# Expert choice in the PEER routing: index decoding and expert lookup done for two heads at a time

A Trainium2 kernel in Tile, reviewed for correctness before it was run.

## The reference

~~~python
import jax, jax.numpy as jnp
from jax import lax
import numpy as np
D_MODEL = 1024
BATCH = 1
SEQ = 512
DEPTH = 1
GRID_W = 64
CTX_LEN = 256
N_HEADS = 16
Q_RANK = 256
KV_RANK = 128
NOPE_DIM = 64
ROPE_DIM = 32
V_DIM = 64
ROPE_THETA = 10000.0
Q_BLOCK = 128
ATTN_SCALE = (NOPE_DIM + ROPE_DIM) ** -0.5
CONV_CH = D_MODEL
CONV_WIDTH = 31
CONV_HALF = CONV_WIDTH // 2
P_HEADS = 8
N_KEYS = 128
N_EXPERTS = N_KEYS * N_KEYS
P_DK = 256
P_TOPK = 16
P_CHUNK = 128
EPS = 1e-6
OFF_Q = 0
OFF_KV = Q_RANK
OFF_CONV = Q_RANK + KV_RANK + ROPE_DIM
OFF_GATE = OFF_CONV + 2 * CONV_CH
N_IN = OFF_GATE + 2 * D_MODEL
kernel_name = "hybrid_mla_conformer_peer_dit_layer"
def rms_norm(x, g):
    xf = x.astype(jnp.float32)
    y = xf * lax.rsqrt(jnp.mean(xf * xf, axis=-1, keepdims=True) + EPS)
    return (y * g.astype(jnp.float32)).astype(x.dtype)
def layer_norm(x, g, b):
    xf = x.astype(jnp.float32)
    mu = jnp.mean(xf, axis=-1, keepdims=True)
    var = jnp.mean(jnp.square(xf - mu), axis=-1, keepdims=True)
    y = (xf - mu) * lax.rsqrt(var + EPS) * g.astype(jnp.float32) + b.astype(jnp.float32)
    return y.astype(x.dtype)
def modulate(h, shift, scale):
    return h * (1 + scale) + shift
def axial_rope_tables(n_tok):
    rows = n_tok // GRID_W
    r = jnp.repeat(jnp.arange(rows, dtype=jnp.int32), GRID_W)
    col = jnp.tile(jnp.arange(GRID_W, dtype=jnp.int32), rows)
    n_freq = ROPE_DIM // 4
    freq = ROPE_THETA ** (-jnp.arange(n_freq, dtype=jnp.float32) / n_freq)
    ang = jnp.stack([r[:, None] * freq, col[:, None] * freq], axis=1)
    return jnp.cos(ang), jnp.sin(ang)
def apply_rope(x, cos, sin):
    shp = x.shape
    xr = x.reshape(shp[:-1] + (2, 2, ROPE_DIM // 4)).astype(jnp.float32)
    extra = x.ndim - 3
    c = cos.reshape(cos.shape[:1] + (1,) * extra + cos.shape[1:])
    s = sin.reshape(sin.shape[:1] + (1,) * extra + sin.shape[1:])
    x1, x2 = xr[..., 0, :], xr[..., 1, :]
    out = jnp.stack([x1 * c - x2 * s, x2 * c + x1 * s], axis=-2)
    return out.reshape(shp).astype(x.dtype)
def mla_queries(cq, q_norm_g, w_uq):
    b, n, _ = cq.shape
    q = (rms_norm(cq, q_norm_g) @ w_uq).reshape(b, n, N_HEADS, NOPE_DIM + ROPE_DIM)
    return q[..., :NOPE_DIM], q[..., NOPE_DIM:]
def mla_keys(kvr, kv_norm_g, w_ukv):
    b, n, _ = kvr.shape
    c_kv = rms_norm(kvr[..., :KV_RANK], kv_norm_g)
    kv = (c_kv @ w_ukv).reshape(b, n, N_HEADS, NOPE_DIM + V_DIM)
    return kv[..., :NOPE_DIM], kvr[..., KV_RANK:], kv[..., NOPE_DIM:]
def attend(qn, qr, kn, kr, v):
    s = jnp.einsum('bqhd,bkhd->bhqk', qn, kn) + jnp.einsum('bqhd,bkd->bhqk', qr, kr)
    p = jax.nn.softmax(s.astype(jnp.float32) * ATTN_SCALE, axis=-1).astype(v.dtype)
    return jnp.einsum('bhqk,bkhd->bqhd', p, v)
def attend_blocked(qn, qr, kn, kr, v):
    b, n = qn.shape[:2]
    nb = n // Q_BLOCK
    blk = lambda t: jnp.moveaxis(t.reshape((b, nb, Q_BLOCK) + t.shape[2:]), 1, 0)
    out = lax.map(lambda qs: attend(qs[0], qs[1], kn, kr, v), (blk(qn), blk(qr)))
    return jnp.moveaxis(out, 0, 1).reshape(b, n, N_HEADS, V_DIM)
def conformer_conv(u, conv_w, conv_b, ln_g, ln_b, w_pw):
    a, g = jnp.split(u, 2, axis=-1)
    y = a * jax.nn.sigmoid(g)
    y = lax.conv_general_dilated(y, conv_w[:, None, :], window_strides=(1,),
                                 padding=[(CONV_HALF, CONV_HALF)],
                                 dimension_numbers=('NWC', 'WIO', 'NWC'),
                                 feature_group_count=CONV_CH) + conv_b
    y = jax.nn.silu(layer_norm(y, ln_g, ln_b))
    return y @ w_pw
def merge_branches(u, attn_heads, conv_w, conv_b, ln_g, ln_b, w_pw, w_o_mla, w_out):
    b, n = attn_heads.shape[:2]
    y_a = attn_heads.reshape(b, n, N_HEADS * V_DIM) @ w_o_mla
    y_c = conformer_conv(u[..., OFF_CONV:OFF_GATE], conv_w, conv_b, ln_g, ln_b, w_pw)
    g = jax.nn.sigmoid(u[..., OFF_GATE:])
    return (g[..., :D_MODEL] * y_a + g[..., D_MODEL:] * y_c) @ w_out
def peer_ffn(h, w_pq, sub_keys, u_tab, v_tab):
    shp = h.shape
    toks = h.reshape(-1, P_CHUNK, D_MODEL)
    def chunk(xc):
        q = (xc @ w_pq).reshape(P_CHUNK, P_HEADS, 2, P_DK // 2)
        s = jnp.einsum('thpd,hpkd->thpk', q, sub_keys)
        s_top, i_top = lax.top_k(s, P_TOPK)
        cand = s_top[..., 0, :, None] + s_top[..., 1, None, :]
        best, ci = lax.top_k(cand.reshape(P_CHUNK, P_HEADS, P_TOPK * P_TOPK), P_TOPK)
        e1 = jnp.take_along_axis(i_top[..., 0, :], ci // P_TOPK, axis=-1)
        e2 = jnp.take_along_axis(i_top[..., 1, :], ci % P_TOPK, axis=-1)
        expert = e1 * N_KEYS + e2
        gate = jax.nn.softmax(best.astype(jnp.float32), axis=-1).astype(xc.dtype)
        act = jax.nn.gelu(jnp.einsum('thkd,td->thk', u_tab[expert], xc), approximate=False)
        return jnp.einsum('thk,thkd->td', gate * act, v_tab[expert])
    return lax.map(chunk, toks).reshape(shp)
def setup_inputs(seed: int = 0) -> dict:
    key = jax.random.key(seed)
    ks = jax.random.split(key, 30)
    nrm = lambda k, s, sc: jax.random.normal(k, s, jnp.float32) * sc
    D = D_MODEL
    return {
        "x": nrm(ks[0], (BATCH, SEQ, D), 1.0),
        "c": nrm(ks[1], (BATCH, D), 1.0),
        "ctx": nrm(ks[2], (BATCH, CTX_LEN, D), 1.0),
        "c_ctx": nrm(ks[3], (D,), 1.0),
        "w_mod": nrm(ks[4], (DEPTH, D, 6 * D), 0.5 * D ** -0.5),
        "b_mod": nrm(ks[5], (DEPTH, 6 * D), 0.01),
        "norm1_g": 1.0 + nrm(ks[6], (DEPTH, D), 0.02),
        "norm2_g": 1.0 + nrm(ks[7], (DEPTH, D), 0.02),
        "w_in": nrm(ks[8], (DEPTH, D, N_IN), D ** -0.5),
        "q_norm_g": 1.0 + nrm(ks[9], (DEPTH, Q_RANK), 0.02),
        "w_uq": nrm(ks[10], (DEPTH, Q_RANK, N_HEADS * (NOPE_DIM + ROPE_DIM)), Q_RANK ** -0.5),
        "kv_norm_g": 1.0 + nrm(ks[11], (DEPTH, KV_RANK), 0.02),
        "w_ukv": nrm(ks[12], (DEPTH, KV_RANK, N_HEADS * (NOPE_DIM + V_DIM)), KV_RANK ** -0.5),
        "w_o_mla": nrm(ks[13], (DEPTH, N_HEADS * V_DIM, D), (N_HEADS * V_DIM) ** -0.5),
        "conv_w": nrm(ks[14], (DEPTH, CONV_WIDTH, CONV_CH), CONV_WIDTH ** -0.5),
        "conv_b": nrm(ks[15], (DEPTH, CONV_CH), 0.01),
        "conv_ln_g": 1.0 + nrm(ks[16], (DEPTH, CONV_CH), 0.02),
        "conv_ln_b": nrm(ks[17], (DEPTH, CONV_CH), 0.01),
        "w_pw": nrm(ks[18], (DEPTH, CONV_CH, D), CONV_CH ** -0.5),
        "w_out": nrm(ks[19], (DEPTH, D, D), D ** -0.5),
        "w_pq": nrm(ks[20], (DEPTH, D, P_HEADS * P_DK), D ** -0.5),
        "sub_keys": nrm(ks[21], (DEPTH, P_HEADS, 2, N_KEYS, P_DK // 2), (P_DK // 2) ** -0.5),
        "u_experts": nrm(ks[22], (DEPTH, N_EXPERTS, D), D ** -0.5),
        "v_experts": nrm(ks[23], (DEPTH, N_EXPERTS, D), 1.0),
        "final_g": 1.0 + nrm(ks[24], (D,), 0.02),
    }
def reference(x, c, ctx, c_ctx, w_mod, b_mod, norm1_g, norm2_g, w_in, q_norm_g, w_uq,
              kv_norm_g, w_ukv, w_o_mla, conv_w, conv_b, conv_ln_g, conv_ln_b, w_pw,
              w_out, w_pq, sub_keys, u_experts, v_experts, final_g):
    n_lat = x.shape[1]
    cos, sin = axial_rope_tables(n_lat)
    for l in range(DEPTH):
        last = l == DEPTH - 1
        mod_lat = (jax.nn.silu(c) @ w_mod[l] + b_mod[l])[:, None, :]
        mod_ctx = jax.nn.silu(c_ctx) @ w_mod[l] + b_mod[l]
        sh1, sc1, g1, sh2, sc2, g2 = jnp.split(mod_lat, 6, axis=-1)
        csh1, csc1, cg1, csh2, csc2, cg2 = jnp.split(mod_ctx, 6, axis=-1)
        h = modulate(rms_norm(x, norm1_g[l]), sh1, sc1)
        u = h @ w_in[l]
        qn, qr = mla_queries(u[..., OFF_Q:OFF_KV], q_norm_g[l], w_uq[l])
        qr = apply_rope(qr, cos, sin)
        kn_l, kr_l, v_l = mla_keys(u[..., OFF_KV:OFF_CONV], kv_norm_g[l], w_ukv[l])
        kr_l = apply_rope(kr_l, cos, sin)
        hc = modulate(rms_norm(ctx, norm1_g[l]), csh1, csc1)
        if last:
            uc = hc @ w_in[l][:, OFF_KV:OFF_CONV]
            kvr_c = uc
        else:
            uc = hc @ w_in[l]
            kvr_c = uc[..., OFF_KV:OFF_CONV]
        kn_c, kr_c, v_c = mla_keys(kvr_c, kv_norm_g[l], w_ukv[l])
        kn = jnp.concatenate([kn_l, kn_c], axis=1)
        kr = jnp.concatenate([kr_l, kr_c], axis=1)
        vv = jnp.concatenate([v_l, v_c], axis=1)
        attn_lat = attend_blocked(qn, qr, kn, kr, vv)
        x = x + g1 * merge_branches(u, attn_lat, conv_w[l], conv_b[l], conv_ln_g[l],
                                    conv_ln_b[l], w_pw[l], w_o_mla[l], w_out[l])
        if not last:
            qn_c, qr_c = mla_queries(uc[..., OFF_Q:OFF_KV], q_norm_g[l], w_uq[l])
            attn_c = attend(qn_c, qr_c, kn_c, kr_c, v_c)
            ctx = ctx + cg1 * merge_branches(uc, attn_c, conv_w[l], conv_b[l], conv_ln_g[l],
                                             conv_ln_b[l], w_pw[l], w_o_mla[l], w_out[l])
        h2 = modulate(rms_norm(x, norm2_g[l]), sh2, sc2)
        x = x + g2 * peer_ffn(h2, w_pq[l], sub_keys[l], u_experts[l], v_experts[l])
        if not last:
            hc2 = modulate(rms_norm(ctx, norm2_g[l]), csh2, csc2)
            ctx = ctx + cg2 * peer_ffn(hc2, w_pq[l], sub_keys[l], u_experts[l], v_experts[l])
    return rms_norm(x, final_g)
_drawn_inputs = setup_inputs
def setup_inputs(seed=0):
    import zlib
    import numpy as np
    out = dict(_drawn_inputs(seed))
    spreads = {}
    factors = {'ctx': 3.87,
     'norm1_g': 6.29,
     'q_norm_g': 8.0,
     'kv_norm_g': 8.0,
     'conv_b': 39.854,
     'conv_ln_g': 30.17,
     'conv_ln_b': 52.531,
     'final_g': 7.959,
     'norm2_g': 4.624}
    for name, (base, spread) in spreads.items():
        noise = np.random.default_rng([zlib.crc32(name.encode()), seed]).standard_normal(out[name].shape)
        drawn = base * np.exp(spread * noise) if base else spread * noise
        out[name] = __import__('jax').numpy.asarray(drawn.astype(out[name].dtype))
    for name, factor in factors.items():
        out[name] = (out[name] * factor).astype(out[name].dtype)
    return out
~~~

## The kernel before

This version passed the check below.

Parts that the change does not touch are left out, as marked.

~~~python
from contextlib import ExitStack
import numpy as np
import concourse.bass as bass
import concourse.tile as tile
from concourse import mybir
from concourse._compat import with_exitstack
F32 = mybir.dt.float32
BF16 = mybir.dt.bfloat16
F32R = mybir.dt.float32r
I32 = mybir.dt.int32
U32 = mybir.dt.uint32
AF = mybir.ActivationFunctionType
ALU = mybir.AluOpType
AX = mybir.AxisListType
PSUM = bass.MemoryType.PSUM
P = 128
D = 1024
KC = 8
SEQ = 512
CTX = 256
NKV = SEQ + CTX
NT = SEQ // P
NH = 16
NOPE = 64
ROPE = 32
HD = NOPE + ROPE
QR = 256
KVR = 128
W = 31
HALF = W // 2
PH = 8
TOPK = 16
NSLOT = PH * TOPK
EPS = 1e-6
SCALE = HD ** -0.5
NEG = -3.0e38
NCAND = 3 * TOPK + (TOPK - 3) * 4
RAW, PARTS, GPB, PTB, DPARTS = 3, 6, 6, 2, 4
RATE = dict(attn=3.5, first=0.01, merge=6, out=2, route=6, scatter=0.4, dense=4.1)
GP = 1
PSTEP, MODSTEP = 4, 2
PIECES, POFF = 1, 1
QPOS = (0, 0, 0)
GATES, GOFF, GSTEP = 4, 3, 6
LATE, N0, NU = 6, 0, 48
GROUPS = [[0, 1], [2, 3]]
GT = 2 * P
TB = 16
CB = 8
KEPT = (12,)
@with_exitstack
def tile_layer(ctx, tc, a, out):
    nc = tc.nc
    te, ve, se, ge, sy = nc.tensor, nc.vector, nc.scalar, nc.gpsimd, nc.sync
    consts = ctx.enter_context(tc.tile_pool(name="consts", bufs=1))
    dram = ctx.enter_context(tc.tile_pool(name="dram", bufs=1, space=bass.MemoryType.DRAM))
    wp = ctx.enter_context(tc.tile_pool(name="wp", bufs=1))
    k4 = ctx.enter_context(tc.tile_pool(name="k4", bufs=14))
    sp = ctx.enter_context(tc.tile_pool(name="sp", bufs=1))
    early = ctx.enter_context(ExitStack())
    ep = early.enter_context(tc.tile_pool(name="ep", bufs=1, side="right"))
    psA = ctx.enter_context(tc.tile_pool(name="psA", bufs=2, space=PSUM))
    psB = ctx.enter_context(tc.tile_pool(name="psB", bufs=2, space=PSUM))
    psV = ctx.enter_context(tc.tile_pool(name="psV", bufs=1, space=PSUM))
    def ps2():
        return psA.tile([P, 1024], F32, name="ps2")
    def ps1():
        return psB.tile([P, 512], F32, name="ps1")
    def big(name, dt=F32):
        return k4.tile([P, D], dt, name=name, tag="k4")
    turn = {"split": False, "w": -1}
    def wtile(name):
        turn["w"] = 0 if turn["split"] else (turn["w"] + 1) % (RAW + PARTS)
        if turn["w"] < RAW:
            return wp.tile([P, D], F32, name=name, tag="w", bufs=RAW)
        return wp.tile([P, D], F32, name=name, tag="wp", bufs=PARTS)
# ... lines 77 to 81 left out
    def parts(raw):
        return two(raw, lambda: wp.tile([P, D], F32R, name="wp", tag="wp", bufs=PARTS))
# ... lines 84 to 87 left out
    def at(x, *i):
        return tuple(t[(slice(None),) + i] for t in x)
    def mm3(o, w, x, start, stop):
        if len(w) == 1:
# ... lines 92 to 96 left out
    ident = consts.tile([P, P], F32)
    sy.dma_start(ident, a["ident"])
    cols = consts.tile([P, 44], F32)
    sy.dma_start(cols, a["cols"])
    n1g, cvb, lng, lnb = (cols[:, 8 * i:8 * i + 8] for i in range(4))
    qng, kvg = cols[:, 32:34], cols[:, 34:35]
    ve.tensor_scalar(qng, qng, SCALE, None, op0=ALU.mult)
    eps_t = consts.tile([P, 1], F32)
    ve.memset(eps_t, EPS)
    ones = consts.tile([P, P], F32)
    ve.memset(ones, 1.0)
    hb = [ep.tile([P, KC, GT], F32, name=f"hb{i}") for i in range(2)]
    hh = tuple(t.bitcast(F32R) for t in hb)
    ckvT = ep.tile([P, NKV], F32)
    KT = [[ep.tile([P if j else HD, NKV], F32, name=f"KT{i}{j}") for j in range(2)] for i in range(2)]
    rows = dram.tile([4, D], F32, name="rows")
    x1d = dram.tile([NT, P, D], F32, name="x1d")
    hTd = dram.tile([P, KC, GT], F32, name="hTd")
    yd = dram.tile([P, KC, GT], F32, name="yd")
    G1R, B2R, A2R, G2R = range(4)
    A1 = consts.tile([P, 2, KC], F32)
    B1 = consts.tile([P, 2, KC], F32)
    A2 = consts.tile([P, KC], F32)
    B2 = consts.tile([P, KC], F32)
    rope = consts.tile([P, NT, 2, 4, 8], F32)
    ccz = consts.tile([P, KC, 32], F32)
    def rstd_of(ss, n, tag="rs"):
        r = sp.tile([P, ss.shape[1]], F32, name=tag, tag=tag, bufs=2)
# ... lines 125 to 127 left out
    def squares(x, acc):
        scr = sp.tile([P, D], BF16, name="scr", tag="sgm", bufs=2)
# ... lines 130 to 138 left out
    def mod_bias(r):
        modr = sp.tile([P, 512], F32, name="modr", tag="c2", bufs=2)
        sy.dma_start(modr, a["bm"][:, r])
        return modr
    def mod_end(r, ps, modr=None):
        modr = modr or mod_bias(r)
        ve.tensor_add(modr, ps, modr)
        if r == 2:
            ng = sp.tile([P, 512], F32, name="ng", tag="c2", bufs=2)
            sy.dma_start(ng, a["n2r"])
            ve.scalar_tensor_tensor(modr[0:64], modr[0:64], 1.0, ng[0:64], op0=ALU.add, op1=ALU.mult)
        if r:
            pT = ps1()
# ... lines 152 to 161 left out
    def conv_in(y):
        def piece(m):
            glu = cvb_.tile([P, SEQ + 2 * HALF], F32, name="glu")
# ... lines 165 to 174 left out
            sg = sp.tile([P, SEQ], F32, name="sg", tag="c2", bufs=2)
            se.activation(sg, pg, AF.Sigmoid)
            ve.tensor_mul(glu[:, HALF:HALF + SEQ], pa, sg)
            yo = cvb_.tile([P, SEQ], F32, name="yo")
            se.activation(yo, glu[:, 0:SEQ], AF.Identity, bias=cvb[:, m:m + 1], scale=cvw[:, m, 0:1])
            for w in range(1, W - 1):
                ve.scalar_tensor_tensor(yo, glu[:, w:w + SEQ], cvw[:, m, w:w + 1], yo, op0=ALU.mult, op1=ALU.add)
            for o, c in ((y[:, m], slice(0, GT)), (yo[:, GT:], slice(GT, SEQ))):
                ve.scalar_tensor_tensor(o, glu[:, W - 1 + c.start:W - 1 + c.stop], cvw[:, m, W - 1:W], yo[:, c],
                                       op0=ALU.mult, op1=ALU.add)
            sy.dma_start(yd[:, m], yo[:, GT:])
        return [lambda m=m: piece(m) for m in range(KC)]
    def conv_norm(y):
# ... lines 188 to 191 left out
        mu = sp.tile([P, GT], F32, name="mu", tag="mu", bufs=2)
        se.mul(mu, pm[:, :GT], 1.0 / D)
        for q in range(2):
            yv = y[:, 4 * q:4 * q + 4]
            ve.tensor_sub(yv, yv, mu[:, None, :].to_broadcast([P, 4, GT]))
            se.activation(raw[q], yv, AF.Square)
        pv = ps2()
        for k in range(KC):
            te.matmul(pv[:, :GT], ones, raw[k // 4][:, k % 4], start=k == 0, stop=k == KC - 1)
        rd = sp.tile([P, GT], F32, name="rd", tag="mu", bufs=2)
# ... lines 202 to 204 left out
        for q in range(2):
            yv = y[:, 4 * q:4 * q + 4]
            ve.tensor_mul(yv, yv, rd[:, None, :].to_broadcast([P, 4, GT]))
            for j in range(4):
                k = 4 * q + j
# ... lines 210 to 215 left out
    lc = ctx.enter_context(tc.tile_pool(name="lc", bufs=1))
    cvw = lc.tile([P, KC, W], F32)
    iota = lc.tile([P, P], F32)
    Wz = [lc.tile([P, 4, 63], F32, name=f"Wz{i}") for i in range(2)]
# ... lines 220 to 222 left out
    cva = conv.enter_context(tc.tile_pool(name="cva", bufs=1))
    h2nd = tuple(cva.tile([P, KC, GT], F32R, name=f"h2nd{i}") for i in range(2))
    cvb_ = conv.enter_context(tc.tile_pool(name="cvb", bufs=2))
    y = ep.tile([P, KC, GT], F32, name="y", tag="y")
# ... lines 227 to 232 left out
    with tc.tile_pool(name="tmp0", bufs=1) as t0:
        cc = t0.tile([P, KC, 2], F32)
# ... lines 235 to 237 left out
        ss6 = t0.tile([P, 6], F32)
# ... lines 239 to 243 left out
        wkv = t0.tile([P, KC, KVR + ROPE], F32)
        kvn = t0.tile([P, 6, KVR + ROPE], F32)
        krp = t0.tile([P, 6, 3, ROPE], F32)
        sskv = t0.tile([P, 6], F32)
        ve.memset(krp, 0.0)
        ps = psV.tile([P, D], F32, name="acc")
# ... lines 250 to 254 left out
        for i in range(6):
            ve.tensor_scalar(xs[i], xs[i], rs6[:, i:i + 1], None, op0=ALU.mult)
            pt = ps2()
            for k in range(KC):
# ... lines 259 to 269 left out
        for m in range(2):
            for j in range(2):
                ve.tensor_copy(B1[:, m, 4 * j:4 * j + 4], pTv[:, :, 32 * j + m])
                ve.scalar_tensor_tensor(A1[:, m, 4 * j:4 * j + 4], pTv[:, :, 64 + 32 * j + m], 1.0,
                                        n1g[:, 4 * j:4 * j + 4], op0=ALU.add, op1=ALU.mult)
        def modulate(m, t, k):
            if k % 2:
                se.activation(t, t, AF.Identity, bias=B1[:, m, k:k + 1], scale=A1[:, m, k:k + 1])
            else:
                ve.tensor_scalar(t, t, A1[:, m, k:k + 1], B1[:, m, k:k + 1], op0=ALU.mult, op1=ALU.add)
        for g, o in enumerate((hh, h2nd)):
            for q in range(2):
                ks = slice(4 * q, 4 * q + 4)
                v = hT[g][q]
                for k in range(4 * q, 4 * q + 4):
# ... lines 285 to 290 left out
        sy.dma_start(rope, a["rope"])
        sy.dma_start(iota, a["iota"])
        for k in range(KC):
            modulate(1, hcT[k // 4][:, k % 4], k)
# ... lines 295 to 304 left out
        tmpr = t0.tile([P, NT, 4, 2, 8], F32)
# ... lines 306 to 316 left out
        for i in range(6):
            ve.tensor_scalar(kvn[:, i, :KVR], kvn[:, i, :KVR], rskv[:, i:i + 1], None, op0=ALU.mult)
        pk = ps2()
        for i in range(6):
            te.transpose(pk[:, i * P:(i + 1) * P], kvn[:, i, :KVR], ident)
        ve.tensor_scalar(ckvT, pk[:, :NKV], kvg, None, op0=ALU.mult)
        pk2 = ps2()
        for i in range(6):
# ... lines 325 to 328 left out
    ep2 = early.enter_context(tc.tile_pool(name="ep2", bufs=1, side="right"))
    def queries(tiles, hx):
        cqT = sp.tile([P, 2, GT], F32, name="cqT", tag="sgm", bufs=2)
        QT = [[None, None] for _ in tiles]
        return QT, [lambda: query_in(tiles, hx, cqT)] + [lambda hf=hf: query_half(tiles, cqT, QT, hf) for hf in range(2)]
    def query_in(tiles, hx, cqT):
        wq = [wload(a["w_q"], i, 4) for i in range(2)]
        cqn = sp.tile([P, 2, QR], F32, name="cqn", tag="c2", bufs=2)
        ssq = sp.tile([P, 2], F32, name="ssq", tag="ssq")
        for i, t in enumerate(tiles):
            ps = ps1()
            ts = slice(i * P, (i + 1) * P)
            for k in range(KC):
                w = wq[k // 4]
# ... lines 343 to 346 left out
        for i, t in enumerate(tiles):
            ve.tensor_scalar(cqn[:, i], cqn[:, i], rs[:, i:i + 1], None, op0=ALU.mult)
            pt = ps1()
            for c in range(2):
                te.transpose(pt[:, c * P:(c + 1) * P], cqn[:, i, c * P:(c + 1) * P], ident)
            for c in range(2):
                ve.tensor_scalar(cqT[:, c, i * P:(i + 1) * P], pt[:, c * P:(c + 1) * P], qng[:, c:c + 1], None,
                                 op0=ALU.mult)
    def query_half(tiles, cqT, QT, hf):
        qn = [big("qn") for _ in tiles]
# ... lines 357 to 365 left out
        for i, t in enumerate(tiles):
            q = qn[i][:, :8 * HD].rearrange("p (a c) -> p a c", a=4)[:, :, NOPE:NOPE + 2 * ROPE]
            q = q.rearrange("p a (s d f) -> p a s d f", s=4, d=2)
            q1, q2 = q[:, :, :, 0], q[:, :, :, 1]
            cb = rope[:, t, 0][:, None].to_broadcast([P, 4, 4, 8])
            sb = rope[:, t, 1][:, None].to_broadcast([P, 4, 4, 8])
            tm = sp.tile([P, 4, 4, 4, 8], F32, name="rt", tag="c2", bufs=2)
            ve.tensor_mul(tm[:, 0], q1, cb)
# ... lines 374 to 389 left out
    def attention(tiles, QT, fillers, wide=False):
# ... lines 391 to 398 left out
        def keys(hp):
            kt2 = KT[hp % 2]
            for g in range(2):
                pk = ps1()
                c = slice(g * 384, (g + 1) * 384)
                te.matmul(pk[:, :384], wk[:, hp * P:(hp + 1) * P], ckvT[:, c], start=True, stop=True)
                se.copy(kt2[0][:NOPE, c], pk[:NOPE, :384])
                se.copy(kt2[1][NOPE:, c], pk[NOPE:, :384])
            vv = ep2.tile([P, NKV], F32, name="vv", tag="vv", bufs=2)
# ... lines 408 to 415 left out
        def scores(h, i, st):
# ... lines 417 to 420 left out
            for c0, c1 in ((0, 512), (512, NKV)):
                te.matmul(ps[:, c0:c1], q, kt[:, c0:c1], start=True, stop=True)
            mx = st[:, h % 2:h % 2 + 1]
            ve.tensor_reduce(mx, ps[:, :NKV], axis=AX.X, op=ALU.max, negate=True)
            pr = ep2.tile([P, NKV], F32, name="pr", tag="pr", bufs=2)
            se.activation(pr, ps[:, :NKV], AF.Exp, bias=mx, accum_out=st[:, 2 + h % 2:3 + h % 2])
            return pr
        def probs(pr):
            pt = psV.tile([P, D], F32, name="acc") if wide else ps2()
            for kt in range(6):
                te.transpose(pt[:, kt * P:(kt + 1) * P], pr[:, kt * P:(kt + 1) * P], ident)
            PT = ep2.tile([P, NKV], F32, name="PT", tag="PT", bufs=PTB)
            se.copy(PT, pt[:, :NKV])
            return PT
        def values(hp, i, PTs, st, af):
            vv = vvs[hp]
            rb = sp.tile([P, 2], F32, name="rb", tag="rb", bufs=2)
            ve.reciprocal(rb, st[:, 2:4])
            po = ps1()
            for h2 in range(2):
                te.matmul(po[64 * h2:64 * h2 + 64, P:2 * P], rb[:, h2:h2 + 1].to_broadcast([P, NOPE]), ident,
                          start=True, stop=True, tile_position=(0, 64 * h2))
            for kt in range(6):
                for h2 in range(2):
                    te.matmul(po[64 * h2:64 * h2 + 64, :P], vv[:, kt * P + 64 * h2:kt * P + 64 * h2 + 64],
                              PTs[h2][:, kt * P:(kt + 1) * P], start=kt == 0, stop=kt == 5,
                              tile_position=(0, 64 * h2))
            rt = sp.tile([P, P], F32, name="rt2", tag="rt2")
            se.copy(rt, po[:, P:2 * P])
            ve.tensor_mul(af[:, i * P:(i + 1) * P], rt, po[:, :P])
            if split and i == len(tiles) - 1:
                se.copy(ah[hp // 4][:, hp % 4], af)
                ve.tensor_sub(al[hp // 4][:, hp % 4], af, ah[hp // 4][:, hp % 4])
        units = [(2 * hp + h2, i) for hp in range(NH // 2) for i in range(len(tiles)) for h2 in range(2)]
        pend, PTs, sts, afs = None, {}, {}, {}
        def finish(u, pr):
            h, i = u
            PTs[h, i] = probs(pr)
            if h % 2:
                values(h // 2, i, (PTs.pop((h - 1, i)), PTs.pop((h, i))), sts.pop((h // 2, i)), afs[h // 2])
        for n, (h, i) in enumerate(units):
            if h % 2 == 0:
                if i == 0:
                    keys(h // 2)
                    hp = h // 2
                    afs[hp] = sp.tile([P, GT], F32, name="af", tag="mu", bufs=2) if split else ah[hp // 4][:, hp % 4]
                sts[h // 2, i] = sp.tile([P, 4], F32, name="st", tag="st", bufs=4)
            cur = scores(h, i, sts[h // 2, i])
            if pend:
                finish(*pend)
            pend = ((h, i), cur)
            for f in fillers.get(n, ()):
                f()
            beside("attn")
        finish(*pend)
        return (ah, al) if split else (ah,)
    def gate(c, hv, sg):
        pg = ps1()
        for j, n in enumerate(("w_ga", "w_gc")):
            w = wload(a[n], c)
            for k in range(KC):
                mm3(pg[:, j * GT:(j + 1) * GT], at(w, k), hv[k], k == 0, k == KC - 1)
        se.activation(sg, pg, AF.Sigmoid)
    def merge(tiles, hx, aT, normed, steps=(), ready={}):
        split = turn["split"]
        m = [[big("mT", F32R if split else F32).rearrange("p (k t) -> p k t", k=4) for _ in range(2)]
             for _ in range(1 + split)]
        hv = [at(hx, k, slice(0, GT)) for k in range(KC)]
        av, mv = ([tuple(t[k // 4][:, k % 4] for t in x) for k in range(KC)] for x in (aT, m))
        sv = None
        for c in range(KC):
            sg = ready.get(c)
            if sg is None:
                sg = sp.tile([P, 2 * GT], F32, name="sgm", tag="sgm", bufs=2)
                gate(c, hv, sg)
            py = ps1()
            for j, (n, x) in enumerate((("w_o", av), ("w_pw", sv))):
                w = wload(a[n], c)
                if j == 1 and c == 0:
                    sT = normed()
                    sv = x = [tuple(t[k // 4][:, k % 4] for t in sT) for k in range(KC)]
                for k in range(KC):
                    mm3(py[:, j * GT:(j + 1) * GT], at(w, k), x[k], k == 0, k == KC - 1)
            ve.tensor_mul(sg, py, sg)
            o = sg[:, :GT] if split else mv[c][0]
            ve.tensor_add(o, sg[:, :GT], sg[:, GT:])
            if split:
                se.copy(mv[c][0], o)
                ve.tensor_sub(mv[c][1], o, mv[c][0])
            for f in steps[c:c + 1]:
                f()
            beside("merge")
        x1 = [big("x1") for _ in tiles]
        for i, t in enumerate(tiles):
            sy.dma_start(x1[i], a["x"][t * P:(t + 1) * P])
        g1 = row(G1R, big("g1"))
        pss = [ps2() for _ in tiles]
        for k in range(KC):
            w = wload(a["w_out"], k, 1)
            for i in range(2):
                for hf in range(2):
                    sl = slice(512 * hf, 512 * hf + 512)
                    mm3(pss[i][:, sl], at(mv[k], slice(i * P, (i + 1) * P)), at(w, 0, sl), k == 0, k == KC - 1)
            beside("out")
        for i, t in enumerate(tiles):
            tm = big("xo")
            ve.tensor_mul(tm, pss[i], g1)
            ve.tensor_add(x1[i], x1[i], tm)
            if t in GROUPS[0]:
                sy.dma_start(x1d[t], x1[i])
        return x1
    def norm2(tiles, x1, natural):
        if natural:
            ra, rb = row(A2R, big("A2")), row(B2R, big("B2"))
        cols = [big("h2T").rearrange("p (k t) -> p k t", k=4) for _ in range(2)]
        h2 = []
        for i, t in enumerate(tiles):
            o = slice(i * P, (i + 1) * P)
            ss = sp.tile([P, 1], F32, name="ss1", tag="ss1", bufs=2)
            squares(x1[i], ss)
            rs = rstd_of(ss, D)
            h = big("h2")
            if natural:
                ve.scalar_tensor_tensor(h, x1[i], rs, ra, op0=ALU.mult, op1=ALU.mult)
                ve.tensor_add(h, h, rb)
            else:
                ve.tensor_scalar(h, x1[i], rs, None, op0=ALU.mult)
            pt = ps2()
            for k in range(KC):
                te.transpose(pt[:, k * P:(k + 1) * P], h[:, k * P:(k + 1) * P], ident)
            if natural:
                pv = pt.rearrange("p (k t) -> p k t", k=KC)
                ve.tensor_copy(cols[0][:, :, o], pv[:, :4])
                se.copy(cols[1][:, :, o], pv[:, 4:])
            else:
                for k in range(KC):
                    c, sl = cols[k // 4][:, k % 4, o], slice(k * P, (k + 1) * P)
                    if k % 2:
                        se.activation(c, pt[:, sl], AF.Identity, bias=B2[:, k:k + 1], scale=A2[:, k:k + 1])
                    else:
                        ve.tensor_scalar(c, pt[:, sl], A2[:, k:k + 1], B2[:, k:k + 1], op0=ALU.mult, op1=ALU.add)
            h2.append(h)
        hl = []
        if not natural:
            for q in range(2):
                hi = big("h2hi", F32R).rearrange("p (k t) -> p k t", k=4)
                lo = big("h2lo", F32R).rearrange("p (k t) -> p k t", k=4)
                se.copy(hi, cols[q])
                ve.tensor_sub(lo, cols[q], hi)
                hl += [(hi[:, j], lo[:, j]) for j in range(4)]
        return h2, [(cols[k // 4][:, k % 4],) for k in range(KC)], hl
    def top16(vals, idx, src, tmp):
        ve.max(vals[:, 0:8], src)
        ve.max_index(idx[:, 0:8], vals[:, 0:8], src)
        ve.match_replace(tmp, vals[:, 0:8], src, NEG)
        ve.max(vals[:, 8:16], tmp)
        ve.max_index(idx[:, 8:16], vals[:, 8:16], tmp)
    def key_scores(h, qT, subT, sc):
        pss = ps1()
        for p in range(2):
            hp = 2 * h + p
            te.matmul(pss[:, p * P:(p + 1) * P], qT[p],
                      subT[hp // 8][:, (hp % 8) * P:(hp % 8 + 1) * P], start=True, stop=True)
        se.copy(sc, pss[:, :2 * P].rearrange("p (a b) -> p a b", a=2))
    def choose(h, sc, r):
        sl = slice(h * TOPK, (h + 1) * TOPK)
        gt, ee = r["gt"], r["ee"][:, :, sl]
        st = sp.tile([P, 2, TOPK], F32, name="stop", tag="stop", bufs=2)
        it = sp.tile([P, 2, TOPK], U32, name="itop", tag="itop", bufs=2)
        tmp = sp.tile([P, P], F32, name="tk", tag="tk", bufs=2)
        for p in range(2):
            top16(st[:, p], it[:, p], sc[:, p], tmp)
        cand = sp.tile([P, NCAND], F32, name="cand", tag="cand", bufs=2)
        for a0, a1, n, o in ((0, 3, TOPK, 0), (3, TOPK, 4, 3 * TOPK)):
            v = cand[:, o:o + (a1 - a0) * n].rearrange("p (a b) -> p a b", b=n)
            ve.tensor_tensor(v, st[:, 0, a0:a1, None].to_broadcast([P, a1 - a0, n]),
                             st[:, 1, None, :n].to_broadcast([P, a1 - a0, n]), op=ALU.add)
        ci = sp.tile([P, 6, TOPK], U32, name="ci", tag="ci", bufs=2)
        j = ci[:, 0]
        top16(gt[:, h], j, cand, tmp[:, :NCAND])
        ve.tensor_single_scalar(ci[:, 1], j, 4, op=ALU.logical_shift_right)
        ve.tensor_single_scalar(ci[:, 2], j, 2, op=ALU.logical_shift_right)
        ve.scalar_tensor_tensor(ci[:, 4], ci[:, 2], 9.0, ci[:, 1], op0=ALU.subtract, op1=ALU.max)
        ve.tensor_scalar(ci[:, 3], j, 48.0, 12.0, op0=ALU.is_lt, op1=ALU.mult)
        ve.tensor_single_scalar(ci[:, 3], ci[:, 3], 3, op=ALU.bitwise_or)
        ve.tensor_tensor(ci[:, 5], j, ci[:, 3], op=ALU.bitwise_and)
        itf = sp.tile([P, 2, TOPK], BF16, name="itf", tag="itf", bufs=2)
        ve.tensor_copy(itf, it)
        eq = sp.tile([P, 2, 16, 16], BF16, name="eq", tag="c2", bufs=2)
        ve.tensor_tensor(eq, ci[:, 4:6, :, None].to_broadcast([P, 2, 16, 16]),
                         iota[:, None, None, :TOPK].to_broadcast([P, 2, 16, 16]), op=ALU.is_equal)
        ve.tensor_tensor(eq, eq, itf[:, :, None, :].to_broadcast([P, 2, 16, 16]), op=ALU.mult)
        ve.tensor_reduce(ee, eq, axis=AX.X, op=ALU.add)
        if r["h2"] is not None:
            ve.scalar_tensor_tensor(r["ef"][:, sl], ee[:, 0], float(P), ee[:, 1], op0=ALU.mult, op1=ALU.add)
            ve.tensor_copy(r["ei"][:, sl], r["ef"][:, sl])
    def gates(gt):
        mx = sp.tile([P, PH], F32, name="mx", tag="mx", bufs=2)
        ve.tensor_copy(mx, gt[:, :, 0])
        ve.tensor_sub(gt, gt, mx[:, :, None].to_broadcast([P, PH, TOPK]))
        se.activation(gt, gt, AF.Exp)
        ve.tensor_reduce(mx, gt, axis=AX.X, op=ALU.add)
        ve.reciprocal(mx, mx)
        ve.tensor_mul(gt, gt, mx[:, :, None].to_broadcast([P, PH, TOPK]))
    def expert_in(r, s):
        g = gp.tile([P, D], F32, name="g", tag="g")
        ge.indirect_dma_start(out=g, out_offset=None, in_=a["u"],
                              in_offset=bass.IndirectOffsetOnAxis(ap=r["ei"][:, s:s + 1], axis=0))
        scr = sp.tile([P, D], BF16, name="scu", tag="scu")
        ve.scalar_tensor_tensor(scr, g, 1.0, r["h2"], op0=ALU.mult, op1=ALU.mult, accum_out=r["act"][:, s:s + 1])
    last = {}
    def finish(acc, t, alloc, x1=None):
        o = alloc("o")
        if x1 is None:
            x1 = alloc("x1r")
            sy.dma_start(x1, x1d[t])
        ve.tensor_mul(o, acc, last["g2"])
        ve.tensor_add(o, o, x1)
        ss = sp.tile([P, 1], F32, name="ssf", tag="ssf", bufs=2)
        se.activation(x1, o, AF.Square, accum_out=ss)
        rs = rstd_of(ss, D, "rsf")
        ve.scalar_tensor_tensor(o, o, rs, last["fg"], op0=ALU.mult, op1=ALU.mult)
        sy.dma_start(out[t * P:(t + 1) * P], o)
    def expert_mid(r):
        se.activation(r["act"], r["act"], AF.Gelu)
        ve.tensor_mul(r["act"], r["act"], r["gt"].rearrange("p a b -> p (a b)"))
        pt = ps1()
        te.transpose(pt[:, :P], r["act"], ident)
        te.transpose(pt[:, P:2 * P], r["ef"], ident)
        r["wT"] = sp.tile([P, P], F32, name="wT", tag="wT", bufs=2)
        ve.tensor_copy(r["wT"], pt[:, :P])
        r["iT"] = sp.tile([P, P], I32, name="iT", tag="iT", bufs=2)
        ve.tensor_copy(r["iT"], pt[:, P:2 * P])
    def expert_out(r, i):
        if i == 0:
            r["acc"] = psV.tile([P, D], F32, name="acc")
        acc = r["acc"]
        z = Wz[i % 2]
        ve.tensor_copy(z[:, :, 31], r["wT"][:, i::32])
        gs = []
        for j in range(4):
            tk = 32 * j + i
            g = gp.tile([P, D], F32, name="g", tag="g")
            ge.indirect_dma_start(out=g, out_offset=None, in_=a["v"],
                                  in_offset=bass.IndirectOffsetOnAxis(ap=r["iT"][:, tk:tk + 1], axis=0))
            gs.append(g)
        for c in range(2):
            for j in range(4):
                te.matmul(acc[32 * j:32 * j + 32, 512 * c:512 * c + 512], z[:, j, 31 - i:63 - i],
                          gs[j][:, 512 * c:512 * c + 512], start=i == 0, stop=i == 31,
                          tile_position=(0, 32 * j))
        if i == 31:
            finish(acc, r["t"], lambda n: gp.tile([P, D], F32, name=n, tag="g"))
    def gathers(res):
        q, r = res
        todo = [(1, expert_in, q, s) for s in range(NSLOT)]
        todo.append((0, expert_mid, q))
        us = [(1, expert_in, r, s) for s in range(NSLOT)]
        vs = [(4, expert_out, q, i) for i in range(32 - LATE)]
        todo += vs[:N0]
        vs = vs[N0:]
        todo += us[:NU] + vs + us[NU:]
        todo.append((0, expert_mid, r))
        todo += [(4, expert_out, q, i) for i in range(32 - LATE, 32)]
        todo += [(4, expert_out, r, i) for i in range(32)]
        return iter(todo)
    peer = {"it": None, "due": 0.0}
    def beside(where):
        if peer["it"] is None:
            return
        peer["due"] += RATE[where]
        while peer["due"] > 0:
            u = next(peer["it"], None)
            if u is None:
                peer["it"] = None
                return
            u[1](*u[2:])
            peer["due"] -= u[0]
    def scatter_gates(res, Gd, Gk):
        NB = P // TB
        for i, r in enumerate(res):
            pt = ps1()
            for q, src in enumerate((r["ee"][:, 0], r["ee"][:, 1], r["gt"].rearrange("p a b -> p (a b)"))):
                te.transpose(pt[:, q * P:(q + 1) * P], src, ident)
            tT = sp.tile([P, 3, P], F32, name="tT", tag="c2", bufs=2)
            ve.tensor_copy(tT.rearrange("p a b -> p (a b)"), pt[:, :3 * P])
            for b in range(NB):
                gb = dn.tile([P, P, TB], F32, name="gb", tag="gr", bufs=2)
                for u in range(TB // 4):
                    t0 = b * TB + 4 * u
                    pg = ps1()
                    A = dn.tile([P, 4, P], F32, name="ohA", tag="oh", bufs=2)
                    C = dn.tile([P, 4, P], F32, name="ohC", tag="oc", bufs=2)
                    ve.tensor_tensor(A, iota[:, None, :].to_broadcast([P, 4, P]),
                                     tT[:, 1, t0:t0 + 4, None].to_broadcast([P, 4, P]), op=ALU.is_equal)
                    for v in range(4):
                        e1, gate = tT[:, 0, t0 + v:t0 + v + 1], tT[:, 2, t0 + v:t0 + v + 1]
                        (ge if v < GP else ve).tensor_scalar(C[:, v], iota, e1, gate, op0=ALU.is_equal, op1=ALU.mult)
                        te.matmul(pg[:, v * P:(v + 1) * P], A[:, v], C[:, v], start=True, stop=True)
                    se.copy(gb[:, :, 4 * u:4 * u + 4], pg.rearrange("p (v e) -> p e v", v=4))
                    beside("scatter")
                c0 = 0
                for g, n in zip(Gk, KEPT):
                    se.copy(g[:, :, i * NB + b], gb[:, c0:c0 + n])
                    c0 += n
                sy.dma_start(Gd[:, i * NB + b], gb[:, c0:])
    def split(src, c, name):
        raw = wtile(name) if name == "u" else big(name)
        sy.dma_start(raw, src[c])
        return parts(raw) if name == "u" else two(raw, lambda: dn.tile([P, D], F32R, name=name, tag="vp", bufs=DPARTS))
    def dense(res, h2T, Gd, Gk):
        NB = GT // TB
        accs = [ps2() for _ in res]
        nk = sum(KEPT)
        G = dict(enumerate(g[:, j] for g, n in zip(Gk, KEPT) for j in range(n)))
        def left(q):
            c0 = 2 * q - nk
            if c0 >= 0 and c0 % CB == 0:
                n = min(CB, P - nk - c0)
                gr = dn.tile([P, NB, CB, TB], F32, name="gr", tag="gr", bufs=2)
                sy.dma_start(gr[:, :, :n], Gd[:, :, c0:c0 + n])
                for j in range(n):
                    G[2 * q + j] = gr[:, :, j]
            ph = ps1()
            for j in range(2):
                uh, ul = split(a["ut"], 2 * q + j, "u")
                for k in range(KC):
                    sl = slice(k * P, (k + 1) * P)
                    mm3(ph[:, j * GT:(j + 1) * GT], (uh[:, sl], ul[:, sl]), h2T[k], k == 0, k == KC - 1)
            w = dn.tile([P, 2 * GT], F32, name="hw", tag="oh", bufs=2)
            se.activation(w, ph, AF.Gelu)
            for j in range(2):
                wv = w[:, j * GT:(j + 1) * GT].rearrange("p (b t) -> p b t", t=TB)
                ve.tensor_mul(wv, wv, G.pop(2 * q + j))
            tags = iter(("oc", "ol"))
            return two(w, lambda: dn.tile([P, 2 * GT], F32R, name="wp", tag=next(tags), bufs=2))
        def right(q, w):
            for j in range(2):
                c = 2 * q + j
                v = split(a["v3"], c, "v")
                for i in range(len(res)):
                    ti = slice(j * GT + i * P, j * GT + (i + 1) * P)
                    for d in range(2):
                        sl = slice(512 * d, 512 * d + 512)
                        mm3(accs[i][:, sl], (w[0][:, ti], w[1][:, ti]), (v[0][:, sl], v[1][:, sl]),
                            c == 0, c == P - 1)
        prev = left(0)
        last.update(g2=row(G2R, big("g2")), fg=row(None, big("fg")))
        for q in range(1, P // 2 + 1):
# ... lines 770 to 772 left out
            prev = cur
        while peer["it"] is not None:
            beside("dense")
        for i, r in enumerate(res):
            finish(accs[i], r["t"], big, r["x1"])
    def mod_fillers():
        held = {}
        def part(r, k):
            if k == 0:
                held[r] = psV.tile([P, D], F32, name="acc")
# ... lines 783 to 786 left out
    def back(tiles, x1, natural):
        h2, h2T, parted = norm2(tiles, x1, natural)
        res = []
        for i, t in enumerate(tiles):
            r = dict(t=t, h2=h2[i] if natural else None, x1=x1[i])
            r["gt"] = sp.tile([P, PH, TOPK], F32, name="gt", tag="gt", bufs=4)
            r["ee"] = sp.tile([P, 2, NSLOT], F32, name="ee", tag="ee", bufs=2)
            if natural:
                r["ef"] = sp.tile([P, NSLOT], F32, name="ef", tag="ef", bufs=2)
                r["ei"] = sp.tile([P, NSLOT], I32, name="ei", tag="ei", bufs=2)
                r["act"] = sp.tile([P, NSLOT], F32, name="act", tag="act", bufs=2)
            res.append(r)
        return res, h2T, parted
    def route(res, h2T, now=2, steps={}):
# ... lines 801 to 805 left out
        def pick(h, r, q):
            sc = sp.tile([P, 2, P], F32, name="sc", tag="sc", bufs=2)
            key_scores(h, [q[:, p] for p in range(2)], subT, sc)
            choose(h, sc, r)
        for h in range(PH):
            for f in steps.get(h, ()):
# ... lines 812 to 818 left out
            qT = sp.tile([P, 2, now * P], F32, name="qT", tag="sgm", bufs=2)
# ... lines 820 to 825 left out
        for r in res[:now]:
            gates(r["gt"])
        if now == 1:
            return [lambda h=h: pick(h, res[1], kept[h // 4][:, h % 4]) for h in range(PH)] + \
                [lambda: gates(res[1]["gt"])]
    mf = mod_fillers()
    QT, qsteps = queries(GROUPS[0], hh)
# ... lines 833 to 851 left out
    gp = ctx.enter_context(tc.tile_pool(name="gp", bufs=GPB))
# ... lines 853 to 855 left out
    y = ep.tile([P, KC, GT], F32, name="y", tag="y")
# ... lines 857 to 863 left out
    res, h2T, _ = back(GROUPS[0], x1, True)
    peer["it"] = gathers(res)
    later = route(res, h2T, 1, qat)
    sT = conv_norm(y)
# ... lines 868 to 872 left out
    dn = ctx.enter_context(tc.tile_pool(name="dn", bufs=1, side="right"))
    Gd = dram.tile([P, GT // TB, P - sum(KEPT), TB], F32, name="Gd")
    route(full, h2T)
    Gk = [(dn.tile([P, n * GT], F32, name="gk") if n > 4 else big("gk")).rearrange("p (e b t) -> p e b t", b=GT // TB, t=TB)
# ... lines 877 to 885 left out
def prepare(i):
# ... lines 887 to 890 left out
    o["ctx"] = f["ctx"][0]
    o["cc"] = np.stack([_col(f["c"][0]), _col(f["c_ctx"])], axis=2)
    wm = g("w_mod")
    o["wmod"] = wm.reshape(KC, P, 3, 2, 1024).transpose(2, 0, 1, 3, 4)
# ... lines 895 to 912 left out
    col = np.tile(np.arange(64), SEQ // 64)
    freq = np.float32(10000.0) ** (-np.arange(8, dtype=np.float32) / np.float32(8))
    ang = np.stack([rows[:, None] * freq, col[:, None] * freq], axis=1).astype(np.float32)
    cs = np.stack([np.cos(ang), np.sin(ang)], axis=1).astype(np.float32)
    o["rope"] = np.tile(cs.reshape(NT, P, 2, 2, 8).transpose(1, 0, 2, 3, 4), (1, 1, 1, 2, 1))
    wi = g("w_in")
# ... lines 919 to 923 left out
    uq = g("w_uq").reshape(QR, NH // 2, 2, HD)
    uq = np.concatenate([uq[:, :, 0], uq[:, :, 1, NOPE:], uq[:, :, 1, :NOPE]], axis=2)
    o["wuq"] = uq.reshape(2, P, 4, 384).transpose(2, 1, 0, 3).reshape(4, P, 768)
    wk = g("w_ukv").reshape(KVR, NH, 2, NOPE)
# ... lines 928 to 935 left out
    o["iota"] = np.tile(np.arange(P, dtype=np.float32), (P, 1))
# ... lines 937 to 941 left out
def kernel(**inputs):
# ... lines 943 to 947 left out
    for n, v in arrays.items():
        maps[f"in_{n}_dram"] = v
        aps[n] = nc.dram_tensor(f"in_{n}_dram", v.shape, F32, kind="ExternalInput").ap()
    out = nc.dram_tensor("out_0_dram", (SEQ, D), F32, kind="ExternalOutput").ap()
# ... lines 952 to 956 left out
~~~

## The change

The routing stage decodes the top-16 candidate positions and looks up the two sub-key indices with many short Vector instructions per head. The change keeps the top-16 searches per head, parks their indices in tiles shared by an even and an odd head, and runs decode, one-hot compare, multiply, reduce and expert-id computation once per pair. Half as many small instructions should then pay the fixed Vector cost. The scratch is reused in place so that the `ci` tile keeps its size.

~~~diff
--- before.py
+++ after.py
@@ -582,36 +582,43 @@
             te.matmul(pss[:, p * P:(p + 1) * P], qT[p],
                       subT[hp // 8][:, (hp % 8) * P:(hp % 8 + 1) * P], start=True, stop=True)
         se.copy(sc, pss[:, :2 * P].rearrange("p (a b) -> p a b", a=2))
     def choose(h, sc, r):
-        sl = slice(h * TOPK, (h + 1) * TOPK)
-        gt, ee = r["gt"], r["ee"][:, :, sl]
+        gt = r["gt"]
+        if h % 2 == 0:
+            r["it"] = sp.tile([P, 2, 2, TOPK], U32, name="itop", tag="itop", bufs=2)
+            r["ci"] = sp.tile([P, 3, 2, TOPK], U32, name="ci", tag="ci", bufs=2)
+        it, ci, o2 = r["it"], r["ci"], h % 2
         st = sp.tile([P, 2, TOPK], F32, name="stop", tag="stop", bufs=2)
-        it = sp.tile([P, 2, TOPK], U32, name="itop", tag="itop", bufs=2)
         tmp = sp.tile([P, P], F32, name="tk", tag="tk", bufs=2)
         for p in range(2):
-            top16(st[:, p], it[:, p], sc[:, p], tmp)
+            top16(st[:, p], it[:, p, o2], sc[:, p], tmp)
         cand = sp.tile([P, NCAND], F32, name="cand", tag="cand", bufs=2)
         for a0, a1, n, o in ((0, 3, TOPK, 0), (3, TOPK, 4, 3 * TOPK)):
             v = cand[:, o:o + (a1 - a0) * n].rearrange("p (a b) -> p a b", b=n)
             ve.tensor_tensor(v, st[:, 0, a0:a1, None].to_broadcast([P, a1 - a0, n]),
                              st[:, 1, None, :n].to_broadcast([P, a1 - a0, n]), op=ALU.add)
-        ci = sp.tile([P, 6, TOPK], U32, name="ci", tag="ci", bufs=2)
-        j = ci[:, 0]
-        top16(gt[:, h], j, cand, tmp[:, :NCAND])
-        ve.tensor_single_scalar(ci[:, 1], j, 4, op=ALU.logical_shift_right)
-        ve.tensor_single_scalar(ci[:, 2], j, 2, op=ALU.logical_shift_right)
-        ve.scalar_tensor_tensor(ci[:, 4], ci[:, 2], 9.0, ci[:, 1], op0=ALU.subtract, op1=ALU.max)
-        ve.tensor_scalar(ci[:, 3], j, 48.0, 12.0, op0=ALU.is_lt, op1=ALU.mult)
-        ve.tensor_single_scalar(ci[:, 3], ci[:, 3], 3, op=ALU.bitwise_or)
-        ve.tensor_tensor(ci[:, 5], j, ci[:, 3], op=ALU.bitwise_and)
-        itf = sp.tile([P, 2, TOPK], BF16, name="itf", tag="itf", bufs=2)
-        ve.tensor_copy(itf, it)
-        eq = sp.tile([P, 2, 16, 16], BF16, name="eq", tag="c2", bufs=2)
-        ve.tensor_tensor(eq, ci[:, 4:6, :, None].to_broadcast([P, 2, 16, 16]),
-                         iota[:, None, None, :TOPK].to_broadcast([P, 2, 16, 16]), op=ALU.is_equal)
-        ve.tensor_tensor(eq, eq, itf[:, :, None, :].to_broadcast([P, 2, 16, 16]), op=ALU.mult)
-        ve.tensor_reduce(ee, eq, axis=AX.X, op=ALU.add)
+        top16(gt[:, h], ci[:, 0, o2], cand, tmp[:, :NCAND])
+        if o2 == 0:
+            return
+        sl = slice((h - 1) * TOPK, (h + 1) * TOPK)
+        ee = r["ee"][:, :, sl]
+        c = ci.rearrange("p n a b -> p n (a b)")
+        j, ja, jb = c[:, 0], c[:, 1], c[:, 2]
+        ve.tensor_single_scalar(ja, j, 4, op=ALU.logical_shift_right)
+        ve.tensor_single_scalar(jb, j, 2, op=ALU.logical_shift_right)
+        ve.scalar_tensor_tensor(ja, jb, 9.0, ja, op0=ALU.subtract, op1=ALU.max)
+        ve.tensor_scalar(jb, j, 48.0, 12.0, op0=ALU.is_lt, op1=ALU.mult)
+        ve.tensor_single_scalar(jb, jb, 3, op=ALU.bitwise_or)
+        ve.tensor_tensor(jb, j, jb, op=ALU.bitwise_and)
+        itf = sp.tile([P, 4, TOPK], BF16, name="itf", tag="itf", bufs=2)
+        ve.tensor_copy(itf, it.rearrange("p a b c -> p (a b) c"))
+        eq = sp.tile([P, 4, 16, 16], BF16, name="eq", tag="c2", bufs=2)
+        e3 = eq.rearrange("p a b c -> p (a b) c")
+        ve.tensor_tensor(e3, ci[:, 1:3].rearrange("p n a b -> p (n a b)")[:, :, None].to_broadcast([P, 64, 16]),
+                         iota[:, None, :TOPK].to_broadcast([P, 64, 16]), op=ALU.is_equal)
+        ve.tensor_tensor(eq, eq, itf[:, :, None, :].to_broadcast([P, 4, 16, 16]), op=ALU.mult)
+        ve.tensor_reduce(ee, eq.rearrange("p (n a) b c -> p n (a b) c", n=2), axis=AX.X, op=ALU.add)
         if r["h2"] is not None:
             ve.scalar_tensor_tensor(r["ef"][:, sl], ee[:, 0], float(P), ee[:, 1], op0=ALU.mult, op1=ALU.add)
             ve.tensor_copy(r["ei"][:, sl], r["ef"][:, sl])
     def gates(gt):
~~~

## The check

The check is the build for the chip, then a run in the instruction-level simulator with its race detector on. The run must end, and the outputs must be finite and agree with the reference within bounds. The ways it can end:

A. it passes
B. a data race: two accesses to the same memory (SBUF, PSUM or DRAM) that nothing orders, a PSUM bank conflict among them
C. a semaphore race: a wait that different increments can meet, or an increment or clear that is not ordered with a wait and can change what the wait sees
D. deadlock or hang: instructions wait on each other for ever, whether the build finds the cycle, the simulator stops, or the run times out
E. NaN or inf turns up in an output or on the way
F. wrong values: finite, but they differ from the reference by more than the check allows
G. a read of memory that was never written or still holds another tile's data, or an access out of bounds
H. the build refuses the kernel: no space, an operand or instruction that the hardware rules do not allow, or a check of the builder such as low-precision accumulation
I. the chip stops the program with an error

## The review, before the run

**When the expert ids become available (highest risk).** Before the change, every `choose(h, ...)` with `r["h2"]` set ended by writing `r["ef"][:, sl]` and `r["ei"][:, sl]` for the 16 slots of head h. Now an even head leaves at `if o2 == 0: return`. Slots 0..15 of `ei` are first written at the end of head 1, so `ei` lags by up to one head.

The reader is `expert_in`, whose indirect DMA takes its row index from `r["ei"][:, s:s + 1]`. It is issued from the iterator built by `gathers(res)`. Its first entries are `(1, expert_in, q, s)` for s = 0, 1, 2, ... with q = `res[0]`. That iterator goes live at `peer["it"] = gathers(res)`, just before `later = route(res, h2T, 1, qat)`. It is therefore armed during the first routing pass over `res[0]`.

`RATE` has entries `route=6` and `first=0.01`, and neither call is visible. The natural place is the left-out end of the head loop in `route`. `beside` adds the rate and then runs `while peer["due"] > 0`.
- At 6 per head, the call after head 0 issues slots 0..5.
- At 0.01, due becomes 0.01, which is still positive, so one unit runs: `expert_in(q, 0)`. Due then falls to -0.99.

Either rate was legal before, because head 0 had already filled slots 0..15. Now `ei` has no write at all at that point in program order.

Tile orders a read after writes already traced. It cannot make this gather wait for a write traced later; that later write would instead be ordered after the read. The gather would take row indices from bytes nobody wrote, and the simulator fills those with NaN.

This closes safely only if the hidden call is absent from the first pass or skips head 0. Arming the iterator before `route` argues against that.

**Second token tile.** The `later` picks for `res[1]` also lag by one head, but its gathers come after 128 entries of `res[0]` and an `expert_mid`. By a rough count (1 + 32 × 3.5 = 113 units before merge, then 6 per step) they start with several heads done. This looks safe.

**Slots held across calls.** `itop` and `ci` have `bufs=2` and now live over two calls. With `now=2`, two pairs are live, one per tile. Head 2 of the first tile asks for a slot only after its head 1 has traced the last reads. With `now=1` one pair is live. No slot deadlock.

**Index arithmetic.** `ja = max((j>>2) - 9, j>>4)`: for j = 47 this gives max(2, 2) = 2, and for j = 48 max(3, 3) = 3. Overwriting `ja` is safe because its old value is an elementwise input of the same instruction. `jb` is rebuilt from `j` afterwards as mask 15 or 3, then ANDed. Correct.

**Layouts.** `ci[:, 1:3]` flattens as (n, head, slot). `it` flattens as (p, head, slot), so n and p pair up. `eq` regroups to `[P, 2, 32, 16]` and reduces into `ee[:, :, sl]` of `[P, 2, 32]`. `sl` covers heads h-1 and h in order. Correct.

**Dtypes and precision.** Indices up to 127 are exact in bf16, each row has one nonzero product, and the reduction writes fp32. Unchanged.

**Operand shapes.** The multiply has three free dims, as before. The compare now has two.

**Space.** `eq` is 4·256·2 = 2048 B, equal to existing `c2` tiles. `itop` grows by 2·128 B and `itf` by 2·64 B, 384 B per partition in total; `ci` stays at 384 B. Visible pools sum to nearly 208 KiB, the usable partition size on the Trainium skill's SBUF page. A space refusal is therefore possible but not the first expectation.

**PSUM and semaphores.** No PSUM tile or matmul changes. Tile generates all waits.

**Least trusted place:** the early return on even heads against `expert_in` reading `ei` from the `beside` stream during the first `route`.

Chances: A 23%, B 1%, C 1%, D 4%, E 2%, F 3%, G 57%, H 8%, I 1%.

Forecast: G

## The result

The version read memory that it had not written, or went out of bounds.

~~~text
RuntimeError: Attempt to read data for sbuf tensor ei_4327 (id: 509) accessed memory that's uninitialized
~~~

## The repair

A later version passed the same check. Against the failing version:

~~~diff
--- before.py
+++ after.py
@@ -823,19 +823,20 @@
                 for k in range(KC):
                     mm3(pq[:, p * GT:(p + 1) * GT], at(w, k), h2T[k], k == 0, k == KC - 1)
             pv = pq.rearrange("p (a b) -> p a b", a=2)
             qT = sp.tile([P, 2, now * P], F32, name="qT", tag="sgm", bufs=2)
             se.copy(qT, pv[:, :, :now * P])
             if now == 1:
                 se.copy(kept[h // 4][:, h % 4], pv[:, :, P:])
             for i, r in enumerate(res[:now]):
                 pick(h, r, qT[:, :, i * P:(i + 1) * P])
-            beside("route" if now == 2 else "first")
+            if now == 2 or h % 2:
+                beside("route" if now == 2 else "first")
         for r in res[:now]:
             gates(r["gt"])
         if now == 1:
             return [lambda h=h: pick(h, res[1], kept[h // 4][:, h % 4]) for h in range(PH)] + \
                 [lambda: gates(res[1]["gt"])]
     mf = mod_fillers()
     QT, qsteps = queries(GROUPS[0], hh)
     for f in qsteps:
         f()
~~~

## Why

The fault is in the new early exit of `choose`:

`if o2 == 0: return`

Everything after that line now runs only for odd heads, including `ve.tensor_copy(r["ei"][:, sl], r["ef"][:, sl])`. Before the change, head 0 filled slots 0..15 of `ei` before its `choose` ended. After the change nothing writes `ei` until head 1, which fills slots 0..31 at once.

The consumer was not moved. The diff of the repair shows the end of the head loop in `route`: the `pick` calls, then `beside("route" if now == 2 else "first")`. For the first token group the order in the code is:

1. `peer["it"] = gathers(res)` arms the stream. `peer["due"]` is still 0.0, because `beside` returns before adding anything while the iterator is None.
2. `later = route(res, h2T, 1, qat)` starts with `now == 1`, so only `res[0]` is picked in the loop.
3. Head 0: `pick` calls `choose(0, ...)`, which runs its top-16 searches and returns. `ei` is unwritten.
4. `beside("first")` adds `first=0.01`. Due is 0.01, which passes `while peer["due"] > 0`, so one unit runs: `expert_in(q, 0)`. Due falls to -0.99.
5. That unit issues a gather whose row index is `r["ei"][:, 0:1]`.

The read is traced before any write to that tile. Tile orders accesses that have been traced, so the later write at head 1 cannot come ahead of the gather. The simulator finds the index column never written and reports that `ei_4327` "accessed memory that's uninitialized". The only visible code that reads `ei` is `expert_in`.

By the visible rate it is a single gather. Heads 1 to 7 add 0.01 each and leave due at -0.92, so this call issues no second unit in that pass.

The repair replaces the call by `if now == 2 or h % 2:` around `beside(...)`. With `now == 1` the first call now comes after head 1. It finds due 0.01 and issues the same `expert_in(q, 0)`, but slots 0..31 have been written by then, so Tile sees a write followed by a read and orders them. This cures the fault and does not merely silence the check: the gather uses the intended expert id. Calls at heads 3, 5 and 7 leave due at -0.96, so the later pacing hardly moves.

The `now == 2` half of the condition only keeps the other routing call, `route(full, h2T)`, as it was. The repair touches none of the new decode arithmetic, flattened views, in-place reuse of `ja` and `jb`, or larger `itop`, `itf` and `eq` tiles. The passing run clears those of any fault that this check can see.

The message names neither the instruction nor the head, and the tile number does not say whether `ei` belonged to `res[0]` or `res[1]`. The repair decides this: it changes only after which heads of the first pass `beside` is called, and the error goes away. Where the deferred picks for `res[1]` are called is left out above; the passing run shows that their gathers come late enough.

## On a chip

It would probably do harm, though no chip run is shown. By the code, the gather would take 128 row indices from leftover SBUF bytes and nothing gathers slot 0 again, so that slot's activation would be wrong for the tile's 128 tokens; the visible call passes no bound on the index. The Trainium skill's page "Debugging Trainium Hangs" gives a DMA to an invalid address as a cause of an abort and a hang, so a wild index could also end that way.

## The review in hindsight

The review was right, and for the right reason. The deciding step was to ask when `ei` becomes available rather than only whether the new values are correct: "Now an even head leaves at `if o2 == 0: return`", set against `expert_in` reading `r["ei"][:, s:s + 1]`.

It then worked the pacing out with numbers. It noticed that even a rate of 0.01 passes `while peer["due"] > 0` and issues one unit at once, which is what the `beside` line shown by the repair does after head 0. A reader who took 0.01 to mean "nothing happens in the first pass" would have closed the suspicion wrongly.

The call to `beside` stood in lines left out, so the review inferred its place from the `RATE` entries and from `peer["it"]` being armed just before `route`. It also named a condition that would make this read safe, that the call "skips head 0"; the repair does that by skipping even heads in the first pass.

Its checks of the index arithmetic, layouts, slots and space agree with the later passing run, which kept all of them. No real flaw shows.

## What to carry to other kernels

When work is batched over two trips of a loop, list every reader of its results and find the first point in code order where each one reads. A side stream advanced once per trip may have relied on results being ready after every trip. For a paced stream, compute the first call by hand: with a test of `due > 0` and a count that starts at zero, any positive rate issues a unit at the first call. Tile cannot order a read behind a write that the code emits only later.
